# A change to a kernel

A Trainium2 kernel in raw Bass. Each change is traced through the code before it is run; then its result is given, and at the end why.

## The inputs

From the reference program:

~~~python
D_MODEL = 1024
BATCH = 1
SEQ = 512
DEPTH = 1
HEAD_DIM = 64
Q_BLOCK = 128
NSA_Q_HEADS = 8
NSA_KV_GROUPS = 2
NSA_HPG = NSA_Q_HEADS // NSA_KV_GROUPS
CMP_BLOCK = 32
CMP_STRIDE = 16
CMP_HIDDEN = 4 * HEAD_DIM
SLC_BLOCK = 64
N_SELECT = 16
N_LOCAL_FORCED = 2
WIN = 512
DIL_PATTERNS = ((128, 1), (512, 4), (2048, 16))
DIL_HPG = 4
DIL_HEADS = DIL_HPG * len(DIL_PATTERNS)
REL_BUCKETS = 32
REL_MAX_DIST = 2048
N_HEADS_TOTAL = NSA_Q_HEADS + DIL_HEADS
D_FF = 2816
EPS = 1e-6
NEG = -1e30
BIG = 1e30
NSA_Q_W = NSA_Q_HEADS * HEAD_DIM
NSA_KV_W = NSA_KV_GROUPS * HEAD_DIM
DIL_W = DIL_HEADS * HEAD_DIM
PROJ_WIDTHS = (NSA_Q_W, NSA_KV_W, NSA_KV_W, NSA_KV_W, NSA_KV_W, NSA_KV_W, NSA_KV_W,
               3 * NSA_Q_HEADS, DIL_W, DIL_W, DIL_W, D_MODEL, D_MODEL)
PROJ_WIDTH = sum(PROJ_WIDTHS)
BRANCH_A_W = NSA_Q_W
BRANCH_B_W = DIL_HPG * HEAD_DIM
kernel_name = "hybrid_nsa_dilated_macaron_block"
_drawn_inputs = setup_inputs
def setup_inputs(seed: int = 0) -> dict:
    key = jax.random.key(seed)
    ks = jax.random.split(key, 24)
    def w(k, shape, fan_in):
        return jax.random.normal(k, shape, jnp.float32) * fan_in ** -0.5
    def gain(k):
        return 1.0 + 0.05 * jax.random.normal(k, (DEPTH, D_MODEL), jnp.float32)
    L = DEPTH
    return {
        "x": jax.random.normal(ks[0], (BATCH, SEQ, D_MODEL), jnp.float32),
        "ffn1_norm_pre": gain(ks[1]),
        "ffn1_w_gu": w(ks[2], (L, D_MODEL, 2 * D_FF), D_MODEL),
        "ffn1_w_down": w(ks[3], (L, D_FF, D_MODEL), D_FF),
        "ffn1_norm_post": gain(ks[4]),
        "mix_norm_pre": gain(ks[5]),
        "w_in": w(ks[6], (L, D_MODEL, PROJ_WIDTH), D_MODEL),
        "cmp_pos_k": 0.1 * jax.random.normal(ks[7], (L, CMP_BLOCK, HEAD_DIM), jnp.float32),
        "cmp_w1_k": w(ks[8], (L, CMP_BLOCK * HEAD_DIM, CMP_HIDDEN), CMP_BLOCK * HEAD_DIM),
        "cmp_w2_k": w(ks[9], (L, CMP_HIDDEN, HEAD_DIM), CMP_HIDDEN),
        "cmp_pos_v": 0.1 * jax.random.normal(ks[10], (L, CMP_BLOCK, HEAD_DIM), jnp.float32),
        "cmp_w1_v": w(ks[11], (L, CMP_BLOCK * HEAD_DIM, CMP_HIDDEN), CMP_BLOCK * HEAD_DIM),
        "cmp_w2_v": w(ks[12], (L, CMP_HIDDEN, HEAD_DIM), CMP_HIDDEN),
        "w_branch_nsa": w(ks[13], (L, BRANCH_A_W, D_MODEL), BRANCH_A_W),
        "w_branch_dil": w(ks[14], (L, BRANCH_B_W, D_MODEL), BRANCH_B_W),
        "w_out": w(ks[15], (L, D_MODEL, D_MODEL), D_MODEL),
        "mix_norm_post": gain(ks[16]),
        "ffn2_norm_pre": gain(ks[17]),
        "ffn2_w_gu": w(ks[18], (L, D_MODEL, 2 * D_FF), D_MODEL),
        "ffn2_w_down": w(ks[19], (L, D_FF, D_MODEL), D_FF),
        "ffn2_norm_post": gain(ks[20]),
        "rel_bias": 0.1 * jax.random.normal(ks[21], (REL_BUCKETS, N_HEADS_TOTAL), jnp.float32),
    }
def setup_inputs(seed=0):
    import zlib
    import numpy as np
    out = dict(_drawn_inputs(seed))
    spreads = {}
    factors = {'cmp_pos_k': 5.941, 'ffn2_norm_post': 3.745}
    for name, (base, spread) in spreads.items():
        noise = np.random.default_rng([zlib.crc32(name.encode()), seed]).standard_normal(out[name].shape)
        drawn = base * np.exp(spread * noise) if base else spread * noise
        out[name] = __import__('jax').numpy.asarray(drawn.astype(out[name].dtype))
    for name, factor in factors.items():
        out[name] = (out[name] * factor).astype(out[name].dtype)
    return out
~~~

## The kernel

This version passes the check below. Parts that the changes do not touch are left out, as marked.

~~~python
import math
import concourse.bass as bass
import numpy as np
from concourse import mybir
F32 = mybir.dt.float32
F32R = mybir.dt.float32r
ALU = mybir.AluOpType
ACT = mybir.ActivationFunctionType
AX_X = mybir.AxisListType.X
P = 128
S, D, F = 512, 1024, 2816
NT = S // P
KD = D // P
KF = F // P
HD = 64
NSA_H, NSA_G, HPG = 8, 2, 4
DIL_H, SLOTS = 12, 4
CB, CS = 32, 16
NCMP = (S - CB) // CS + 1
CPAD = 32
# ... lines 21 to 24 left out
BIGGEST = 3e38
# ... lines 26 to 34 left out
NSA_W = 640
CMP_W = 1024
D0_W = 384
D12_W = 256
NSA_AT, CMP_AT = 0, NSA_W
D0_AT = CMP_AT + CMP_W
D1_AT = D0_AT + D0_W
D2_AT = D1_AT + D12_W
TAB_W = D2_AT + D12_W
CMP_ZERO = CB - 1 + CS * (CPAD - 1)
W = 2048
UP, DOWN = KF, KF // 2
# ... lines 47 to 53 left out
BNSA = BDIL + 1
OUT = BNSA + 2
FFN2 = OUT + 4
# ... lines 57 to 103 left out
def layer_kernel(nc, x, g1_pre, w1_gu, w1_down, g1_post, gm_pre, w_in, pos_k, cw1_k, cw2_k,
# ... lines 105 to 109 left out
    K = 1024
    ARENA = 207 * K
    base = (nc.sbuf_base + 31) // 32 * 32
    nc.alloc_sbuf_tensor("arena", [P, ARENA], mybir.dt.uint8)
    def at(name, offset, shape, dt=F32):
        return nc.alloc_sbuf_tensor_at(name, [P] + shape, dt, offset=base + offset)
    xres = at("xres", 0, [KD, S])
    xn_hi = at("xn_hi", 16 * K, [KD, S], F32R)
    xn_lo = at("xn_lo", 32 * K, [KD, S], F32R)
# ... lines 119 to 121 left out
    R = 96 * K
    Y = R + 88 * K
    SM = Y + 16 * K
    hT_hi = at("hT_hi", R, [KF * S], F32R)
    hT_lo = at("hT_lo", R + 44 * K, [KF * S], F32R)
    ysb = at("ysb", Y, [KD, S])
    silu_g = at("silu_g", Y, [2, S])
    h_f32 = at("h_f32", Y + 4 * K, [2, S])
    sq_ffn = at("sq_ffn", 32 * K, [S])
# ... lines 131 to 136 stand in the diff
    qn = at("qn", R, [4, S])
    kv4 = at("kv4", R + 8 * K, [4, S])
    qd = at("qd", R + 16 * K, [6, S])
    kd = at("kd", R + 28 * K, [6, S])
    v_all = at("v_all", R + 40 * K, [NT, D])
    bias_d0 = at("bias_d0", R + 56 * K, [SLOTS, DIL_KEYS])
    bias_d12 = at("bias_d12", R + 60 * K, [8, P])
    bias_cT = at("bias_cT", R + 64 * K, [NSA_G, S])
    o_dil = at("o_dil", R + 68 * K, [3, 4, SLOTS, HD])
# ... lines 146 to 183 left out
    o = [SM]
    def small(name, shape, dt=F32):
        t = at(name, o[0], shape, dt)
        o[0] += (4 * int(np.prod(shape)) + 31) // 32 * 32
        assert o[0] <= ARENA
# ... lines 189 to 194 stand in the diff
    ones = small("ones", [P])
    eps = small("eps", [1])
    gains = small("gains", [6, KD])
# ... lines 198 to 200 left out
    posT = small("posT", [2, 16])
# ... lines 202 to 209 left out
    ps = nc.alloc_psum_tensor("ps", [P, 8, S], F32)
    vec_dram = nc.dram_tensor("bias_by_distance", [20, TAB_W], F32, kind="Internal").ap()
    rep_n = nc.dram_tensor("bias_rows_sparse", [P, NSA_H, NSA_W], F32, kind="Internal").ap()
    rep_d0 = nc.dram_tensor("bias_rows_dense", [P, SLOTS, D0_W], F32, kind="Internal").ap()
    rep_d1 = nc.dram_tensor("bias_rows_strided4", [P, SLOTS, D12_W], F32, kind="Internal").ap()
    rep_d2 = nc.dram_tensor("bias_rows_strided16", [P, SLOTS, D12_W], F32, kind="Internal").ap()
    rep_c = nc.dram_tensor("bias_rows_compressed", [CPAD, NSA_H, CMP_W], F32, kind="Internal").ap()
    st_dram = nc.dram_tensor("dilated_stats", [S, 16], F32, kind="Internal").ap()
    c_dram = nc.dram_tensor("dilated_weights", [S, 8], F32, kind="Internal").ap()
# ... lines 219 to 224 stand in the diff
    consts, vec_mm, vec_copied, vec_stored = sem("consts"), sem("vec_mm"), sem("vec_copied"), sem("vec_stored")
    tab_ready, rows_stored = sem("tab_ready"), sem("rows_stored")
    xT_done = sem("xT_done")
    act_read, dve_read = sem("act_read"), sem("dve_read")
    h_ready, hhi_ready, hlo_ready = sem("h_ready"), sem("hhi_ready"), sem("hlo_ready")
    y_done, y_squared, y_summed = sem("y_done"), sem("y_squared"), sem("y_summed")
    ss_done, sd_ready, rstd_ready, rb_ready = sem("ss_done"), sem("sd_ready"), sem("rstd_ready"), sem("rb_ready")
    x_scaled, x_new, x_new_pool, x_squared = sem("x_scaled"), sem("x_new"), sem("x_new_pool"), sem("x_squared")
    u_ready, xhi_ready, xlo_ready, xlo_pool = sem("u_ready"), sem("xhi_ready"), sem("xlo_ready"), sem("xlo_pool")
    oT_done, o_copied, out_stored = sem("oT_done"), sem("o_copied"), sem("out_stored")
    biases_loaded, bias_n_loaded, cmp_loaded = sem("biases_loaded"), sem("bias_n_loaded"), sem("cmp_loaded")
    wg_loaded, wg_hi_ready, wg_lo_ready = sem("wg_loaded"), sem("wg_hi_ready"), sem("wg_lo_ready")
    gn_done, gates_ready = sem("gn_done"), sem("gates_ready")
    pairs_loaded, blk_ready, bhi_ready, blo_ready = [sem("pair_k_loaded"), sem("pair_v_loaded")], sem("blk_ready"), sem("bhi_ready"), sem("blo_ready")
    hid_ready, c2_done, kc_ready = sem("hid_ready"), sem("c2_done"), sem("kc_ready")
    hidT_done, hidT_ready, g_row_ready, gT_done = sem("hidT_done"), sem("hidT_ready"), sem("g_row_ready"), sem("gT_done")
    s_done, s_biased, p_ready, pT_done, pT_ready, o_read = (
        sem("s_done"), sem("s_biased"), sem("p_ready"), sem("pT_done"), sem("pT_ready"), sem("o_read"))
    yc_ready = sem("yc_ready")
    stats_stored, stats_loaded, e_in, e_ready, c_ready, c_stored, c_loaded = (
        sem("stats_stored"), sem("stats_loaded"), sem("e_in"), sem("e_ready"), sem("c_ready"), sem("c_stored"), sem("c_loaded"))
    w2_loaded = sem("w2_loaded")
    cT_gains = sem("gains_transposed")
    gains_ready = sem("gains_ready")
    o_nsa_read = sem("o_nsa_read")
    pv_done = sem("pv_done")
    odil_scaled, ydT_done, yd_summed, ydhi_ready, ydlo_ready = (
        sem("odil_scaled"), sem("ydT_done"), sem("yd_summed"), sem("ydhi_ready"), sem("ydlo_ready"))
# ... lines 253 to 263 left out
    def stat_dil(row):
        _, j, t, _ = row
        g, slot = j // SLOTS, j % SLOTS
# ... lines 267 to 276 left out
    def paired_views(dst, c):
        out = []
        for h in range(2):
            to = dst[:, c % 2, :].rearrange("p (k h g d) -> p k h g d", h=2, g=2, d=HD)[:, :, h]
# ... lines 281 to 283 left out
    def y_event(p, m):
        if p == 1:
            return (w_used, OUT + m // 2 + 1) if m % 2 else (y_done, KD - 1 + m // 2 + 1)
# ... lines 287 to 293 stand in the diff
        return x_new, (m + 1 if r == 0 else KD + KD // 2 * (r - 1) + m // 2 + 1)
    def square_of(p, m):
        return acc if m == 0 else sq if m % 2 else sq_mix if p == 1 else sq_ffn
    def b_event(m):
        return (b_done, m + 1) if m < KD - 1 else (w_used, BDIL + 1)
    def a_event(m):
        return (a_done, m + 1 - m // 4) if m % 4 < 3 else (w_used, BNSA + m // 4 + 1)
    ALL = DIL + CMP + NSA
    NU = len(ALL)
    block = nc.Block()
    with block:
        @block.sync
        def _(sp):
            for t in range(NT):
                sp.dma_start(x_tok[:, t, :], x[t * P:t * P + P, :]).then_inc(x_loaded[t], 16)
            def load(i, c, first, second):
                if not (isinstance(i, int) and 2 * i + c < 2):
                    sp.wait_ge(lo_ready, 2 * i + (c - 1))
                for dst, src in (first, second):
                    sp.dma_start(dst, src).then_inc(raw_loaded[c % 2], 16)
# ... lines 314 to 324 left out
            def load_cols(n, w, c0):
                v = view(n, 256)
                src = by_k(w[:, c0:c0 + 256])
# ... lines 328 to 360 left out
            for i in range(2):
                v, src = view(BNSA + i, S), by_k(w_bn[:, i * S:i * S + S])
# ... lines 363 to 372 left out
        def _(pool):
            pool.memset(ident[:, :], 0.0).then_inc(consts, 1)
# ... lines 375 to 378 left out
            pool.affine_select(out=ident[:, :], in_=ident[:, :], compare_op=ALU.not_equal, fill=1.0,
                               base=0, pattern=[[-1, P]], channel_multiplier=1).then_inc(consts, 1)
            pool.affine_select(out=valid[:, :], in_=valid[:, :], compare_op=ALU.is_ge, fill=0.0,
                               base=-(CB - 1), pattern=[[0, 1]], channel_multiplier=1).then_inc(consts, 1)
            pool.dma_start(tab[0:BUCKETS, :], rel).then_inc(small_loaded, 16)
            pool.dma_start(onehot_sb[0:BUCKETS + 1, :], onehot).then_inc(small_loaded, 16)
            def add_y(r):
# ... lines 386 to 396 stand in the diff
            for dst, head, at0 in ((rep_n, 0, NSA_AT), (rep_d0, NSA_H, D0_AT), (rep_d1, NSA_H + SLOTS, D1_AT),
                                   (rep_d2, NSA_H + 2 * SLOTS, D2_AT), (rep_c, 0, CMP_AT)):
                rows, heads, width = dst.shape
                src = bass.AP(tensor=vec_dram.tensor, offset=head * TAB_W + at0,
                              ap=[[0, rows], [TAB_W, heads], [1, width]])
                pool.dma_start(dst, src).then_inc(rows_stored, 16)
            pool.wait_ge(rows_stored, 80)
            def spread(rows, step, first, width):
# ... lines 405 to 411 stand in the diff
                pool.dma_start(dst, w2.rearrange("(c p) d -> p c d", p=P)).then_inc(w2_loaded, 16)
            pool.dma_start(bias_d0[:, :, :], spread(rep_d0, 1, P - 1, DIL_KEYS)).then_inc(biases_loaded, 16)
            pool.dma_start(bias_d12[:, 0:4, :], spread(rep_d1, 1, P - 1, P)).then_inc(biases_loaded, 16)
            pool.dma_start(bias_d12[:, 4:8, :], spread(rep_d2, 1, P - 1, P)).then_inc(biases_loaded, 16)
            for g in range(NSA_G):
                for h in range(HPG):
                    src = bass.AP(tensor=rep_c.tensor, offset=(g * HPG + h) * CMP_W + CMP_ZERO - (CB - 1),
                                  ap=[[NSA_H * CMP_W - CS, CPAD], [1, S]])
                    pool.dma_start(bias_cT[h * CPAD:(h + 1) * CPAD, g, :], src).then_inc(cmp_loaded, 16)
            for i, (pair, chunk_ready) in enumerate(((pair_k, act_read), (pair_v, dve_read))):
                pool.wait_ge(chunk_ready, PAIR_PROJ + 3 if i == 0 else 3)
                if i == 0:
                    pool.wait_ge(xhi_ready, 2 * KD)
                for g in range(NSA_G):
                    src = kv4[g * HD:g * HD + HD, i, :]
                    pool.dma_start(pair[0:HD, g, :], src).then_inc(pairs_loaded[i], 16)
                    pool.dma_start(pair[HD:P, g, 0:S - 1], src[:, 1:S]).then_inc(pairs_loaded[i], 16)
            pool.wait_ge(s_done, NDU)
            pool.dma_start(bias_n[:, :, :], spread(rep_n, 1, P - 1, S)).then_inc(bias_n_loaded, 16)
# ... lines 431 to 444 left out
            for g in range(3):
                for r in range(4):
                    c = e_n[:, 0, r, :] if g == 0 else c_p[:, r, g - 1, :]
# ... lines 448 to 454 stand in the diff
            def hi(i, c, paired=False):
                act.wait_ge(raw_loaded[c % 2], 32 * i + 32 * (c // 2 + 1))
                if not (isinstance(i, int) and 2 * i + c < 2):
                    act.wait_ge(w_used, 2 * i + (c - 1))
                for dst, src in paired_views(ring_hi, c) if paired else [(ring_hi[:, c % 2, :], ring_raw[:, c % 2, :])]:
                    e = act.activation(dst, src, ACT.Copy)
                e.then_inc(hi_ready, 1)
            def hi_halves(n):
                act.wait_ge(raw_loaded[n % 2], 32 * (n // 2 + 1))
                act.wait_ge(w_used, n - 1)
                for half, done in ((slice(0, W // 2), hi_half), (slice(W // 2, W), hi_ready)):
                    act.activation(ring_hi[:, n % 2, half], ring_raw[:, n % 2, half], ACT.Copy).then_inc(done, 1)
            def root(i):
                act.wait_ge(ss_done, i)
                act.activation(sd[:, :], ps[:, 4 if i % 2 else 6, 0:S:P], ACT.Sqrt, scale=1.0 / D,
                               bias=eps[:, :]).then_inc(sd_ready, 1)
# ... lines 471 to 486 stand in the diff
                act.wait_ge(*y_event(p, m))
                if m >= 3:
                    act.wait_ge(y_summed, 7 * p + m - 2)
                act.activation(square_of(p, m)[:, :], ps[:, m, :], ACT.Square).then_inc(y_squared, 1)
# ... lines 491 to 504 stand in the diff
                    for c in range(5):
                        act.wait_ge(vec_mm, c + 1)
                        w = min(S, TAB_W - c * S)
                        act.activation(bias_vec[0:20, c * S:c * S + w], ps[0:20, 4 + c % 2, 0:w], ACT.Copy,
                                       scale=-1.0).then_inc(vec_copied, 1)
                with act.Fori(1, UP // 2) as i:
                    for u in range(2):
                        up(i, u)
                n = base + UP + 2
# ... lines 514 to 522 left out
            for i, g in enumerate((g1_pre, g1_post, gm_pre, gm_post, g2_pre, g2_post)):
                act.dma_start(gains_row[i * KD:i * KD + KD, :], g.rearrange("(m p) -> m p", p=P)).then_inc(gains_loaded, 16)
            for i, pos in enumerate((pos_k, pos_v)):
                act.dma_start(gains_row[6 * KD + 16 * i:6 * KD + 16 * i + 16, :],
                               pos.rearrange("(l e) d -> l (e d)", e=2)).then_inc(gains_loaded, 16)
            warm_root()
            for t in range(NT):
                act.wait_ge(x_loaded[t], 16)
                act.activation(ysb[:, 2 * t:2 * t + 2, :].rearrange("p a b -> p (a b)"), x_tok[:, t, :], ACT.Square,
                               accum_out=x_ss[:, t:t + 1]).then_inc(x_sums, 1)
# ... lines 533 to 542 stand in the diff
                    dst = dst.rearrange("p (r l) -> p l r", r=4)
                    src = src.rearrange("p (l r) -> p l r", r=4)
                act.activation(dst, src, ACT.Copy, scale=scale).then_inc(act_read, 1)
            for i in range(NPROJ):
                n = PROJ + i
                act.wait_ge(w_used, n + 1)
                src = ps[:, 2 * (n % 2), :]
                if i < 2:
                    take(qn[:, 2 * i, :], src, -SCALE, False)
# ... lines 552 to 558 left out
                if i == 1:
                    act.wait_ge(wg_loaded, 16)
                    act.activation(wg_hi[:, :, :], wg_raw[:, :, :], ACT.Copy).then_inc(wg_hi_ready, 1)
                if i in (6, 8):
                    act.wait_ge(blk_ready, 2 if i == 6 else 4)
                    act.activation((kb_hi if i == 6 else vb_hi)[:, :, :], blk[:, :, :], ACT.Copy).then_inc(bhi_ready, 1)
            for i in range(NV):
                n = MIX + 2 * i
                act.wait_ge(w_used, n + 1)
                hi_halves(n + 2)
                act.activation(v_all[:, 0:2, 256 * i:256 * i + 256],
                               ps[:, 2 * ((MIX + i) % 2), :].rearrange("p (t c) -> p t c", c=256), ACT.Copy).then_inc(act_read, 1)
# ... lines 571 to 577 left out
            def exps(u):
# ... lines 579 to 587 left out
                for row in ALL[u]:
                    c1 = c0 + P * len(row[3])
                    least, den = stats_of(u)(row)
                    e = act.activation(p_sb[:, u % 2, c0:c1], s_sb[:, u % 2, c0:c1], ACT.Exp, bias=least,
                                       scale=-1.0, accum_out=den)
                    c0 = c1
                e.then_inc(p_ready, 1)
            def take_o(u):
                act.wait_ge(pv_done, u + 1)
                _, j, r0, _ = ALL[u][0]
                rows = len(ALL[u])
                act.activation(o_dil[:, j // SLOTS, r0:r0 + rows, j % SLOTS, :],
                               heads2(ps[:, 5 + u % 2, 0:HD * rows]), ACT.Copy).then_inc(o_read, 1)
            for u in range(NU):
# ... lines 602 to 604 left out
                if u == N0 + 8:
                    act.wait_ge(e_in, 1)
                    act.activation(e_n[:, :, :, :], e_n[:, :, :, :], ACT.Exp, scale=-1.0).then_inc(e_ready, 1)
            act.wait_ge(y_nsa_ready, 1)
            for i in range(NGATE):
                n = GATE + i
                act.wait_ge(w_used, n + 1)
                for c in range(2):
                    e = act.activation(sig[:, 2 * i + c, :], ps[:, 2 * (n % 2) + c, :], ACT.Sigmoid)
                e.then_inc(act_read, 1)
                hi(0, n + 2)
                if i == 4:
                    for c in range(2):
                        act.wait_ge(yd_summed, 3 * (c + 1))
                        act.activation(yd_hi[:, c, :], yd[:, c, :], ACT.Copy).then_inc(ydhi_ready, 1)
                if i == 6:
                    for c in range(4):
                        act.wait_ge(ynT_done, c + 1)
                        act.activation(yn_hi[:, c, :], ps[:, 4 + c, :], ACT.Copy).then_inc(ynhi_ready, 1)
            hi(0, BDIL + 2)
            for i in range(2):
                for m in range(4 * i, 4 * i + 4):
                    act.wait_ge(merged, m + 1)
                    act.activation(xn_hi[:, m, :], mrg[:, m % 2, 1, :], ACT.Copy).then_inc(mhi_ready, 1)
                hi(0, BNSA + i + 2)
            for i in range(4):
                take_y(1, 2 * i)
                take_y(1, 2 * i + 1)
# ... lines 633 to 640 stand in the diff
                act.activation(o_tok[:, :, m * P:m * P + P], ps[:, m % 4, :].rearrange("p (t c) -> p t c", c=P),
                               ACT.Copy).then_inc(o_copied, 1)
        @block.vector
        def _(dve):
            chained = [0]
            def chain(instruction):
                chained[0] += 1
                instruction.then_inc(dve_chain, 1)
                dve.wait_ge(dve_chain, chained[0])
            def lo(i, c, paired=False):
                dve.wait_ge(hi_ready, 2 * i + (c + 1))
                whole = [(ring_lo[:, c % 2, :], ring_raw[:, c % 2, :])]
                rounded = [ring_hi[:, c % 2, :]]
                if paired:
                    whole, rounded = paired_views(ring_lo, c), [dst for dst, _ in paired_views(ring_hi, c)]
                for (dst, src), r in zip(whole, rounded):
                    e = dve.tensor_tensor(dst, src, f32(r), ALU.subtract)
                e.then_inc(lo_ready, 1)
            def lo_halves(n, count):
                for half, ready, at in ((slice(0, W // 2), hi_half, count), (slice(W // 2, W), hi_ready, n + 1)):
                    dve.wait_ge(ready, at)
                    e = dve.tensor_tensor(ring_lo[:, n % 2, half], ring_raw[:, n % 2, half], f32(ring_hi[:, n % 2, half]), ALU.subtract)
                e.then_inc(lo_ready, 1)
            def invert(i):
# ... lines 665 to 689 stand in the diff
                        dve.scalar_tensor_tensor(out=ysb[:, m, :], in0=ysb[:, m, :], scalar=gains[:, g, m:m + 1],
                                                 in1=ps[:, 5, :], op0=ALU.mult, op1=ALU.mult).then_inc(x_scaled, 1)
                    if m % 2:
# ... lines 693 to 711 stand in the diff
                    dve.wait_ge(vec_stored, 16)
                with dve.Fori(1, UP // 2) as i:
                    for u in range(2):
                        up(i, u)
                n = base + UP + 2
                lo(0, n)
                with dve.Fori(0, (DOWN - 3) // 2) as i:
                    for u in range(1, 3):
                        lo(i, n + u)
                if p == 0:
                    lo(0, PROJ, paired=True)
                for m in range(1, KD):
                    sum_y(p, m)
                add_y(p, g)
            dve.memset(tab[BUCKETS:BUCKETS + 1, :], -MASKED).then_inc(tab_ready, 1)
            for m in range(KD):
                if m == 2:
                    dve.wait_ge(sd_ready, 1)
# ... lines 730 to 746 stand in the diff
            chain(dve.memset(vc_diag[:, :, :], 0.0))
            chain(dve.memset(kc_pad[:, :, :], 0.0))
            def take(dst, src, scale, strided):
                if strided:
                    dst = dst.rearrange("p (r l) -> p l r", r=4)
                    src = src.rearrange("p (l r) -> p l r", r=4)
                dve.tensor_scalar(dst, src, scale, None, ALU.mult).then_inc(dve_read, 1)
            def blocks(i, pair):
# ... lines 755 to 760 left out
                for g in range(NSA_G):
                    src = pair[:, g, :].rearrange("p (n l) -> p l n", l=CS)
                    for half in range(2):
                        dst = blk[:, 8 * half:8 * half + 8, g * CPAD:g * CPAD + NCMP]
# ... lines 765 to 768 left out
            for i in range(NPROJ):
                n = PROJ + i
                dve.wait_ge(w_used, n + 1)
                src = ps[:, 2 * (n % 2) + 1, :]
# ... lines 773 to 807 left out
            for g in range(NSA_G):
                rows = slice(g * HD, g * HD + HD)
                dve.tensor_copy(kc_pad[rows, g, :], ps[rows, 5, g * CPAD:g * CPAD + CPAD])
            for h in range(HPG):
                rows = slice(h * CPAD, (h + 1) * CPAD)
# ... lines 813 to 821 left out
            def add_bias(u):
# ... lines 823 to 835 left out
                for row in ALL[u]:
                    c1 = c0 + P * len(row[3])
                    least, _ = stats_of(u)(row)
                    e = dve.tensor_tensor_reduce(out=s_sb[:, u % 2, c0:c1], in0=ps[:, u % 3, c0:c1], in1=bias_of(row),
                                                 scale=1.0, scalar=BIGGEST, op0=ALU.add, op1=ALU.min, accum_out=least)
# ... lines 841 to 929 left out
            for i in range(NGATE):
                if i != 3:
                    lo(0, GATE + i + 2)
                if i == 3:
                    for c in range(2):
                        for g in range(3):
                            dve.wait_ge(ydT_done, 3 * c + g + 1)
                            src = ps[:, 4 + (3 * c + g) % 4, :]
                            if g == 0:
                                dve.tensor_copy(yd[:, c, :], src).then_inc(yd_summed, 1)
                            else:
                                dve.wait_ge(yd_summed, 3 * c + g)
                                dst = yd[:, c, :].rearrange("p (l r) -> p r l", r=4)
# ... lines 943 to 945 left out
                if i == 4:
                    for c in range(2):
                        dve.wait_ge(ydhi_ready, c + 1)
                        dve.tensor_tensor(yd_lo[:, c, :], yd[:, c, :], f32(yd_hi[:, c, :]), ALU.subtract).then_inc(ydlo_ready, 1)
                if i == 6:
                    for c in range(4):
                        dve.wait_ge(ynhi_ready, c + 1)
                        dve.tensor_tensor(yn_lo[:, c, :], ps[:, 4 + c, :], f32(yn_hi[:, c, :]), ALU.subtract).then_inc(ynlo_ready, 1)
            dve.wait_ge(act_read, PAIR_FFN2)
            for m in range(KD):
                dve.wait_ge(*b_event(m))
                dve.tensor_tensor(sig[:, KD + m, :], sig[:, KD + m, :], ps[:, 4 + m % 4, :], ALU.mult).then_inc(b_gated, 1)
            lo(0, BDIL + 2)
            for m in range(KD):
# ... lines 960 to 962 left out
                dve.tensor_tensor(mrg[:, m % 2, 0, :], sig[:, m, :], ps[:, m % 4, :], ALU.mult).then_inc(a_gated, 1)
                dve.wait_ge(a_gated, m + 1)
                dve.tensor_tensor(mrg[:, m % 2, 1, :], mrg[:, m % 2, 0, :], sig[:, KD + m, :], ALU.add).then_inc(merged, 1)
                for done in ([m - 1] if m else []) + ([m] if m == KD - 1 else []):
                    dve.wait_ge(mhi_ready, done + 1)
                    dve.tensor_tensor(xn_lo[:, done, :], mrg[:, done % 2, 1, :], f32(xn_hi[:, done, :]),
                                      ALU.subtract).then_inc(mlo_ready, 1)
                if m % 4 == 3:
                    lo(0, BNSA + m // 4 + 2)
            for i in range(4):
                for m in (2 * i, 2 * i + 1):
                    if m:
# ... lines 975 to 990 stand in the diff
                        for i, (a, b) in enumerate(MODES):
                            e = pe.matmul(ps[:, 2 * slot + c, :], part(a, slot, k * 256 + c * P, P), xn[b][:, k, :],
                                          start=(k == 0 and i == 0), stop=(k == KD - 1 and i == 2))
                e.then_inc(w_used, 1)
            def keep_warm(n, bank):
                for _ in range(n):
                    pe.matmul(ps[:, bank, 0:P], ident[:, :], ident[:, :], start=True, stop=True)
            def column_sums(bank, src, first, last):
                for t in range(NT):
                    e = pe.matmul(ps[:, bank, t * P:t * P + P], src[:, t * P:t * P + P], ones[:, :],
                                  start=(first and t == 0), stop=last, skip_group_check=True)
                return e
            def spread_rstd(i, bank, warm):
                keep_warm(warm, 6 if i == 0 else 3)
                pe.wait_ge(rstd_ready, i + 1)
                for t in range(NT):
# ... lines 1007 to 1019 stand in the diff
                spread_rstd(2 * p + 1, 5, 3)
                keep_warm(8, 3)
            def ffn(base, pair0, h0, p, norm):
# ... lines 1023 to 1036 stand in the diff
                                e = pe.matmul(ps[:, m, :], part(a, n0 % 2, kk * D + m * P, P), hT[b][:, at_k],
                                              start=(start and kk == 0 and q == 0), stop=(stop and kk == 1 and q == 2),
                                              skip_group_check=True)
                        if stop and m < KD - 1:
                            e.then_inc(y_done, 1)
                    e.then_inc(w_used, 1)
                for u in range(2):
                    up(0, u)
                if p == 0:
                    pe.wait_ge(small_loaded, 32)
                    pe.wait_ge(tab_ready, 1)
                    for c in range(5):
                        if c >= 2:
                            pe.wait_ge(vec_copied, c - 1)
# ... lines 1051 to 1056 left out
                pe.wait_ge(hlo_ready, h0 + UP - 2)
                if p == 0:
                    pe.wait_ge(vec_copied, 5)
# ... lines 1060 to 1064 left out
                pe.wait_ge(hlo_ready, h0 + UP)
                down(0, DOWN - 1, stop=True)
                norm_y(p)
            pe.wait_ge(consts, 6)
# ... lines 1069 to 1074 stand in the diff
                    if m == 0:
# ... lines 1076 to 1087 stand in the diff
                    pe.wait_ge(act_read, 2 * i + (PAIR_PROJ + u - 1))
                    pe.wait_ge(dve_read, 2 * i + (u - 1))
                cols_step((PROJ + u) % 2, 1 if isinstance(i, int) and i == 0 and u == 0 else None)
# ... lines 1091 to 1095 left out
            def compress(i):
# ... lines 1097 to 1107 left out
                e.then_inc(w_used, 1)
            for i in range(NV):
# ... lines 1110 to 1112 left out
                pe.wait_ge(act_read, PAIR_PROJ + NPROJ + i - 1)
# ... lines 1114 to 1154 left out
            def operands(row):
                before, after = widen(row)
                kind, h, t, keys = row
                if kind[0] == "d":
                    rows = slice((h % 2) * HD, (h % 2) * HD + HD)
# ... lines 1160 to 1162 left out
                else:
                    g = h // HPG
                    rows = slice(g * HD, g * HD + HD)
# ... lines 1166 to 1279 left out
            for m in range(KD):
# ... lines 1281 to 1286 left out
                e.then_inc(b_done if m < KD - 1 else w_used, 1)
            pe.wait_ge(act_read, PAIR_FFN2)
            for m in range(KD):
# ... lines 1290 to 1298 left out
                e.then_inc(a_done if m % 4 < 3 else w_used, 1)
            pe.wait_ge(b_gated, KD)
            for i in range(4):
# ... lines 1302 to 1306 left out
                for k, c in order:
                    if i == 0 and c == 0:
                        pe.wait_ge(mlo_ready, k + 1)
                    for q, (a, b) in enumerate(MODES):
                        e = pe.matmul(ps[:, 2 * i + c, :], part(a, n % 2, k * 256 + c * P, P), xn[b][:, k, :],
                                      start=(k == 0 and q == 0), stop=(k == KD - 1 and q == 2))
# ... lines 1313 to 1319 stand in the diff
                if m >= 4:
                    pe.wait_ge(o_copied, m - 3)
                for t in range(NT):
                    e = pe.transpose(ps[:, m % 4, t * P:t * P + P], xres[:, m, t * P:t * P + P], ident[:, :])
# ... lines 1324 to 1340 left out
        args.append(nc.dram_tensor(name, a.shape, mybir.dt.from_np(a.dtype), kind="ExternalInput").ap())
# ... lines 1342 to 1345 left out
~~~

## The check

Each version is built for the chip and then run in the instruction-level simulator with its race detector on. The run must end, and the outputs must be finite and agree with the reference within bounds. A version can fail by a data race, a semaphore race, a deadlock, NaN or inf, wrong values, a read of memory that it has not written, or a refusal by the build. The simulator fills memory that was never written with NaN and refuses most reads of bytes that still belong to an earlier tile.

## Change 1, to the kernel above

~~~diff
--- before.py
+++ after.py
@@ -131,6 +131,7 @@
     sq_mix = at("sq_mix", R, [S])
     x_tok = at("x_tok", R, [NT, D])
     gains_row = at("gains_row", R + 16 * K, [P])
+    x_sq = at("x_sq", R + 28 * K, [KD, S])
     onehot_sb = at("onehot_sb", R + 56 * K, [TAB_W])
     bias_vec = at("bias_vec", R + 68 * K, [TAB_W])
     o_tok = at("o_tok", R, [NT, D])
@@ -189,6 +190,7 @@
         return t
     sq = small("sq", [S])
     acc = small("acc", [S])
+    rb = at("rb", SM, [S])
     hid_k = at("hid_k", SM, [2, 64])
     hid_v = at("hid_v", SM + 2 * K, [2, NSA_G, HPG, CPAD])
     ident = small("ident", [P])
@@ -219,6 +221,7 @@
     sem = lambda name: nc.alloc_semaphore(name)
     raw_loaded = [sem("raw_loaded0"), sem("raw_loaded1")]
     hi_half = sem("hi_half")
+    g_scaled, up_scaled, x_summed = sem("g_scaled"), sem("up_scaled"), sem("x_summed")
     hi_ready, lo_ready, w_used = sem("hi_ready"), sem("lo_ready"), sem("w_used")
     x_loaded = [sem(f"x_loaded{t}") for t in range(NT)]
     small_loaded, gains_loaded, x_sums = sem("small_loaded"), sem("gains_loaded"), sem("x_sums")
@@ -287,7 +290,9 @@
         first, end = (0, PROJ) if p == 0 else (KD - 1 + 4, STEPS)
         return (y_done, first + m + 1) if m < KD - 1 else (w_used, end)
     def xlo_event(r, m):
-        return xlo_pool if m % 2 else xlo_ready, KD // 2 * r + m // 2 + 1
+        if r == 1:
+            return (xlo_pool, m // 2 + 1) if m % 2 else (xlo_ready, KD + m // 2 + 1)
+        return xlo_ready, m + 1 if r == 0 else KD + KD // 2 + m + 1
     def x_event(r, m):
         if r and m % 2:
             return x_new_pool, KD // 2 * (r - 1) + m // 2 + 1
@@ -386,26 +391,22 @@
                 for m in range(1, KD, 2):
                     pool.wait_ge(x_scaled, KD * (r - 1) + m + 1)
                     pool.tensor_tensor(xres[:, m, :], xres[:, m, :], ysb[:, m, :], ALU.add).then_inc(x_new_pool, 1)
-            def split_norm(r):
+            def split_norm():
                 for m in range(1, KD, 2):
-                    pool.wait_ge(xhi_ready, KD * r + m + 1)
+                    pool.wait_ge(xhi_ready, KD + m + 1)
                     pool.tensor_tensor(xn_lo[:, m, :], ysb[:, m, :], f32(xn_hi[:, m, :]), ALU.subtract).then_inc(xlo_pool, 1)
-            split_norm(0)
-            pool.wait_ge(vec_copied, 5)
-            pool.dma_start(vec_dram, bias_vec[0:20, :]).then_inc(vec_stored, 16)
-            pool.wait_ge(vec_stored, 16)
-            for dst, head, at0 in ((rep_n, 0, NSA_AT), (rep_d0, NSA_H, D0_AT), (rep_d1, NSA_H + SLOTS, D1_AT),
-                                   (rep_d2, NSA_H + 2 * SLOTS, D2_AT), (rep_c, 0, CMP_AT)):
-                rows, heads, width = dst.shape
-                src = bass.AP(tensor=vec_dram.tensor, offset=head * TAB_W + at0,
-                              ap=[[0, rows], [TAB_W, heads], [1, width]])
-                pool.dma_start(dst, src).then_inc(rows_stored, 16)
-            pool.wait_ge(rows_stored, 80)
+            def sum_squares():
+                for m in range(1, KD):
+                    pool.wait_ge(x_squared, KD + m + 1)
+                    if m > 1:
+                        pool.wait_ge(x_summed, m - 1)
+                    pool.tensor_tensor(acc[:, :], x_sq[:, 0, :] if m == 1 else acc[:, :], x_sq[:, m, :],
+                                       ALU.add).then_inc(x_summed, 1)
             def spread(rows, step, first, width):
                 n, heads, w = rows.shape
                 return bass.AP(tensor=rows.tensor, offset=first, ap=[[heads * w - step, n], [w, heads], [1, width]])
             add_y(1)
-            split_norm(1)
+            split_norm()
             pool.wait_ge(w_used, PROJ)
             pool.dma_start(wg_raw[:, :, :], by_k(w_in[:, GN:GN + 24])).then_inc(wg_loaded, 16)
             for dst, w2 in ((w2k[:, :, 0, :], cw2_k), (w2k[:, :, 1, :], cw2_k), (w2v[:, :, :], cw2_v)):
@@ -448,7 +449,7 @@
                     pool.tensor_tensor(o_dil[:, g, r, :, :], o_dil[:, g, r, :, :],
                                        c.unsqueeze(2).broadcast_to([P, SLOTS, HD]), ALU.mult).then_inc(odil_scaled, 1)
             add_y(2)
-            split_norm(2)
+            sum_squares()
             add_y(3)
         @block.scalar
         def _(act):
@@ -471,16 +472,20 @@
             def warm_root():
                 act.wait_ge(consts, 6)
                 act.activation(warm[:, :], eps[:, :], ACT.Sqrt, scale=1.0 / D, bias=eps[:, :])
-            def split_norm(r):
+            def split_norm():
+                for m in range(KD):
+                    act.wait_ge(*x_event(1, m))
+                    act.activation(ysb[:, m, :], xres[:, m, :], ACT.Square).then_inc(x_squared, 1)
+                root(2)
+                for m in range(KD):
+                    act.wait_ge(u_ready, m + 1)
+                    act.activation(xn_hi[:, m, :], ysb[:, m, :], ACT.Copy).then_inc(xhi_ready, 1)
+            def round_x(r, g):
                 for m in range(KD):
                     act.wait_ge(*x_event(r, m))
-                    act.activation(ysb[:, m, :], xres[:, m, :], ACT.Square).then_inc(x_squared, 1)
-                root(2 * r)
-                round_x(r)
-            def round_x(r):
-                for m in range(KD):
-                    act.wait_ge(u_ready, KD * r + m + 1)
-                    act.activation(xn_hi[:, m, :], ysb[:, m, :], ACT.Copy).then_inc(xhi_ready, 1)
+                    act.activation(xn_hi[:, m, :], xres[:, m, :], ACT.Copy, scale=gains[:, g, m:m + 1]).then_inc(xhi_ready, 1)
+                    if r:
+                        act.activation(x_sq[:, m, :], xres[:, m, :], ACT.Square).then_inc(x_squared, 1)
             def take_y(p, m):
                 if m == 0:
                     warm_root()
@@ -491,14 +496,16 @@
                 act.activation(ysb[:, m, :], ps[:, m, :], ACT.Copy)
             def ffn(base, pair0, h0, p):
                 def up(i, u):
-                    slot = (base + u) % 2
-                    act.wait_ge(w_used, 2 * i + (base + u + 1))
-                    if not (isinstance(i, int) and 2 * i + u < 2):
-                        act.wait_ge(h_ready, 2 * i + (h0 + u - 1))
-                    act.activation(silu_g[:, u, :], ps[:, 2 * slot, :], ACT.Silu).then_inc(act_read, 1)
-                    hi(i, base + u + 2)
+                    act.wait_ge(g_scaled, 2 * i + (h0 + u + 1))
+                    act.activation(silu_g[:, u, :], silu_g[:, u, :], ACT.Silu).then_inc(act_read, 1)
+                    if not (isinstance(i, int) and 2 * i + u == 0):
+                        hi(i, base + u + 2)
                     act.wait_ge(h_ready, 2 * i + (h0 + u + 1))
                     act.activation(hT_hi[:, bass.ds(i * (2 * S) + u * S, S)], h_f32[:, u, :], ACT.Copy).then_inc(hhi_ready, 1)
+                hi(0, base + 1)
+                hi(0, base + 2)
+                if p:
+                    root(4)
                 for u in range(2):
                     up(0, u)
                 if p == 0:
@@ -533,10 +540,10 @@
             act.wait_ge(x_sums, NT)
             act.activation(sd[:, :], x_ss[:, :], ACT.Sqrt, scale=1.0 / D, bias=eps[:, :]).then_inc(sd_ready, 1)
             hi(0, 0)
-            hi(0, 1)
-            round_x(0)
+            act.wait_ge(gains_ready, 1)
+            round_x(0, 0)
             ffn(FFN1, 0, 0, 0)
-            split_norm(1)
+            split_norm()
             hi(0, PROJ + 1, paired=True)
             def take(dst, src, scale, strided):
                 if strided:
@@ -633,8 +640,7 @@
                 if i < 3:
                     hi(0, OUT + i + 2)
             root(3)
-            split_norm(2)
-            hi(0, FFN2 + 1)
+            round_x(2, 4)
             ffn(FFN2, PAIR_FFN2, UP, 2)
             for m in range(KD):
                 act.wait_ge(oT_done, m + 1)
@@ -665,25 +671,26 @@
                 dve.wait_ge(sd_ready, i + 1)
                 dve.reciprocal(rstd[:, :], sd[:, :]).then_inc(rstd_ready, 1)
                 dve.wait_ge(rb_ready, i + 1)
-            def split_norm(r, g):
-                if r:
-                    invert(2 * r)
-                else:
-                    dve.wait_ge(rb_ready, 1)
+            def split_norm(g):
+                invert(2)
                 for m in range(KD + 1):
                     if m < KD:
                         dve.scalar_tensor_tensor(out=ysb[:, m, :], in0=xres[:, m, :], scalar=gains[:, g, m:m + 1],
                                                  in1=ps[:, 7, :], op0=ALU.mult, op1=ALU.mult).then_inc(u_ready, 1)
                     if m % 2:
-                        dve.wait_ge(xhi_ready, KD * r + m)
+                        dve.wait_ge(xhi_ready, KD + m)
                         dve.tensor_tensor(xn_lo[:, m - 1, :], ysb[:, m - 1, :], f32(xn_hi[:, m - 1, :]),
                                           ALU.subtract).then_inc(xlo_ready, 1)
+            def lo_x(r, g, m):
+                dve.wait_ge(xhi_ready, KD * r + m + 1)
+                dve.scalar_tensor_tensor(out=xn_lo[:, m, :], in0=xres[:, m, :], scalar=gains[:, g, m:m + 1],
+                                         in1=f32(xn_hi[:, m, :]), op0=ALU.mult, op1=ALU.subtract).then_inc(xlo_ready, 1)
             def sum_y(p, m):
                 dve.wait_ge(y_squared, KD * p + m + 1)
                 if m >= 2:
                     dve.wait_ge(y_summed, 7 * p + m - 1)
                 dve.tensor_tensor(acc[:, :], acc[:, :], square_of(p, m)[:, :], ALU.add).then_inc(y_summed, 1)
-            def add_y(p, g):
+            def add_y(p, g, then=None):
                 invert(2 * p + 1)
                 for m in range(KD + 1):
                     if m < KD:
@@ -693,19 +700,37 @@
                         dve.wait_ge(x_scaled, KD * p + m)
                         dve.tensor_tensor(xres[:, m - 1, :], xres[:, m - 1, :], ysb[:, m - 1, :],
                                           ALU.add).then_inc(x_new, 1)
+                    if then and m >= 2:
+                        then(m - 2)
+                if then:
+                    then(KD - 1)
             def ffn(base, pair0, h0, p, g):
                 def up(i, u):
+                    first = isinstance(i, int) and 2 * i + u < 2
                     slot = (base + u) % 2
+                    dve.wait_ge(w_used, 2 * i + (base + u + 1))
+                    if not first:
+                        dve.wait_ge(h_ready, 2 * i + (h0 + u - 1))
+                        dve.wait_ge(hhi_ready, 2 * i + (h0 + u - 1))
+                        dve.wait_ge(hlo_ready, 2 * i + (h0 + u - 1))
+                    dve.tensor_tensor(silu_g[:, u, :], ps[:, 2 * slot, :], rb[:, :], ALU.mult).then_inc(g_scaled, 1)
+                    dve.tensor_tensor(h_f32[:, u, :], ps[:, 2 * slot + 1, :], rb[:, :], ALU.mult).then_inc(up_scaled, 1)
                     dve.wait_ge(act_read, 2 * i + (pair0 + u + 1))
-                    if not (isinstance(i, int) and 2 * i + u < 2):
-                        dve.wait_ge(hhi_ready, 2 * i + (h0 + u - 1))
-                    dve.tensor_tensor(h_f32[:, u, :], silu_g[:, u, :], ps[:, 2 * slot + 1, :],
-                                      ALU.mult).then_inc(h_ready, 1)
-                    lo(i, base + u + 2)
+                    dve.wait_ge(up_scaled, 2 * i + (h0 + u + 1))
+                    dve.tensor_tensor(h_f32[:, u, :], silu_g[:, u, :], h_f32[:, u, :], ALU.mult).then_inc(h_ready, 1)
+                    if not (first and u == 0):
+                        lo(i, base + u + 2)
                     dve.wait_ge(hhi_ready, 2 * i + (h0 + u + 1))
                     at_j = bass.ds(i * (2 * S) + u * S, S)
                     dve.tensor_tensor(hT_lo[:, at_j], h_f32[:, u, :], f32(hT_hi[:, at_j]),
                                       ALU.subtract).then_inc(hlo_ready, 1)
+                lo(0, base + 1)
+                lo(0, base + 2)
+                if p:
+                    invert(4)
+                else:
+                    dve.wait_ge(rb_ready, 1)
+                chain(dve.tensor_copy(rb[:, :], ps[:, 7, :]))
                 for u in range(2):
                     up(0, u)
                 if p == 0:
@@ -730,17 +755,21 @@
                     dve.reciprocal(rstd[:, :], sd[:, :]).then_inc(rstd_ready, 1)
                 dve.wait_ge(xT_done, m + 1)
                 dve.tensor_copy(xres[:, m, :], ps[:, m % 4, :]).then_inc(x_new, 1)
-            dve.wait_ge(cT_gains, 1)
-            chain(dve.tensor_copy(gains[:, :, :].rearrange("p a b -> p (a b)"), ps[:, 5, 0:6 * KD]))
-            dve.tensor_copy(posT[:, :, :].rearrange("p a b -> p (a b)"), ps[:, 5, 6 * KD:80])
-            for g in (1, 5):
-                e = dve.tensor_scalar(gains[:, g, :], gains[:, g, :], 0.5, None, ALU.mult)
-            chain(e)
+                if m == 3:
+                    dve.wait_ge(cT_gains, 1)
+                    chain(dve.tensor_copy(gains[:, :, :].rearrange("p a b -> p (a b)"), ps[:, 5, 0:6 * KD]))
+                    dve.tensor_copy(posT[:, :, :].rearrange("p a b -> p (a b)"), ps[:, 5, 6 * KD:80])
+                    for g in (1, 5):
+                        e = dve.tensor_scalar(gains[:, g, :], gains[:, g, :], 0.5, None, ALU.mult)
+                    e.then_inc(gains_ready, 1)
+                    dve.wait_ge(gains_ready, 1)
+            for m in range(2):
+                lo_x(0, 0, m)
             lo(0, 0)
-            lo(0, 1)
-            split_norm(0, 0)
+            for m in range(2, KD):
+                lo_x(0, 0, m)
             ffn(FFN1, 0, 0, 0, 1)
-            split_norm(1, 2)
+            split_norm(2)
             lo(0, PROJ + 1, paired=True)
             dve.wait_ge(*xlo_event(1, KD - 2))
             dve.wait_ge(*xlo_event(1, KD - 1))
@@ -975,16 +1004,16 @@
                         sum_y(1, m)
                 if i < 3:
                     lo(0, OUT + i + 2)
-            add_y(1, 3)
-            split_norm(2, 4)
-            lo(0, FFN2 + 1)
+            add_y(1, 3, lambda m: lo_x(2, 4, m))
             ffn(FFN2, PAIR_FFN2, UP, 2, 5)
         @block.tensor
         def _(pe):
             def part(kind, slot, k0, width):
                 return ring[kind][:, slot, k0:k0 + width]
-            def cols_step(slot, norm=None):
+            def cols_step(slot, norm=None, between={}):
                 for k in range(KD):
+                    if k in between:
+                        between[k]()
                     if norm is not None:
                         pe.wait_ge(*xlo_event(norm, k))
                     for c in range(2):
@@ -1007,13 +1036,16 @@
                     e = pe.matmul(ps[:, bank, t * P:t * P + P], rstd[:, t:t + 1].broadcast_to([P, P]), ident[:, :],
                                   start=True, stop=True)
                 e.then_inc(rb_ready, 1)
-            def split_norm(r):
+            def split_norm():
                 for m in range(KD):
-                    pe.wait_ge(x_squared, KD * (r - 1) + m + 1)
+                    pe.wait_ge(x_squared, m + 1)
                     e = column_sums(6, ysb[:, m, :], m == 0, m == KD - 1)
                 e.then_inc(ss_done, 1)
-                spread_rstd(2 * r, 7, 3)
+                spread_rstd(2, 7, 3)
                 keep_warm(6, 3)
+            def sum_x():
+                pe.wait_ge(x_summed, KD - 1)
+                column_sums(6, acc[:, :], True, True).then_inc(ss_done, 1)
             def norm_y(p):
                 pe.wait_ge(y_summed, 7 * p + 7)
                 column_sums(4, acc[:, :], True, True).then_inc(ss_done, 1)
@@ -1023,14 +1055,16 @@
                 def up(i, u):
                     pe.wait_ge(lo_ready, 2 * i + (base + u + 1))
                     if not (isinstance(i, int) and 2 * i + u < 2):
-                        pe.wait_ge(h_ready, 2 * i + (h0 + u - 1))
-                    cols_step((base + u) % 2, norm if isinstance(i, int) and 2 * i + u == 0 else None)
+                        pe.wait_ge(up_scaled, 2 * i + (h0 + u - 1))
+                    first = isinstance(i, int) and i == 0
+                    cols_step((base + u) % 2, norm if first and u == 0 else None,
+                              {3: sum_x, 6: lambda: spread_rstd(4, 7, 0)} if first and u == 1 and p else {})
                 def down(i, u, order=range(KD), start=False, stop=False):
                     n0 = base + UP + u
                     pe.wait_ge(lo_ready, 2 * i + (n0 + 1))
                     for m in order:
                         if start and m == 0:
-                            pe.wait_ge(h_ready, h0 + UP)
+                            pe.wait_ge(up_scaled, h0 + UP)
                         for kk in range(2):
                             at_k = bass.ds(i * (4 * S) + (2 * u + kk) * S, S)
                             for q, (a, b) in enumerate(MODES):
@@ -1069,6 +1103,9 @@
             pe.wait_ge(consts, 6)
             keep_warm(14, 6)
             for m in range(KD):
+                if m == 4:
+                    pe.wait_ge(gains_loaded, 128)
+                    pe.transpose(ps[:, 5, 0:80], gains_row[0:80, :], ident[0:80, 0:80]).then_inc(cT_gains, 1)
                 if m >= 4:
                     pe.wait_ge(x_new, m - 3)
                 for t in range(NT):
@@ -1076,12 +1113,10 @@
                         pe.wait_ge(x_loaded[t], 16)
                     e = pe.transpose(ps[:, m % 4, t * P:t * P + P], x_tok[:, t, m * P:m * P + P], ident[:, :])
                 e.then_inc(xT_done, 1)
-            pe.wait_ge(gains_loaded, 128)
-            pe.transpose(ps[:, 5, 0:80], gains_row[0:80, :], ident[0:80, 0:80]).then_inc(cT_gains, 1)
-            spread_rstd(0, 7, 8)
-            keep_warm(30, 6)
+            spread_rstd(0, 7, 0)
+            keep_warm(8, 6)
             ffn(FFN1, 0, 0, 0, 0)
-            split_norm(1)
+            split_norm()
             def proj(i, u):
                 pe.wait_ge(lo_ready, 2 * i + (PROJ + u + 1))
                 if not (isinstance(i, int) and i == 0):
@@ -1313,7 +1348,6 @@
                     if k == KD - 1:
                         e.then_inc(w_used if c else y_done, 1)
             norm_y(1)
-            split_norm(2)
             ffn(FFN2, PAIR_FFN2, UP, 2, 2)
             for m in range(KD):
                 pe.wait_ge(*x_event(3, m))
~~~

### Trace

1. Hunks in order.
 - 131: new view `x_sq`, 16 KiB at R+28K.
 - 189: new view `rb` at SM, 2 KiB, over `sq`.
 - 219: semaphores `g_scaled`, `up_scaled`, `x_summed`.
 - 287: `xlo_event` counts per round.
 - 386: Pool `split_norm` is reduced to round 1; `split_norm(0)`, the `vec_dram` store, the five `rep_*` fills and the waits on `vec_copied`, `vec_stored`, `rows_stored` go; `sum_squares` comes in.
 - 448: Pool's `split_norm(2)` becomes `sum_squares()`.
 - 471, 491, 533, 633: ACT `round_x` from `xres` and gains, `up` in place on `silu_g`, `hi` order.
 - 665, 693, 730, 975: DVE `lo_x`, `add_y(then)`, `up` with `rb`, gains at m == 3.
 - 975 to 1313: PE `between`, `sum_x`, `up_scaled` waits, gains transpose at m == 4, fewer warmers.

2. Startup, PE and DVE. At m = 4 PE waits `gains_loaded, 128`, transposes into bank 5 and increments `cT_gains`, then waits `x_new, 1`. DVE at m = 3 waits `cT_gains, 1` after four `x_new` increments. Could these two block each other? PE's gains transpose stands before its wait on `x_new`, and transposes 0 to 3 need no `x_new`, so both proceed. The gains copy goes through `chain`, the last scaling carries `gains_ready`, and ACT waits `gains_ready, 1` before `round_x(0, 0)` reads `gains[:, 0, ...]`. The gains bytes are written before both readers.

3. Round 0 split. ACT waits `x_event(0, m)`, that is `x_new >= m + 1`, and writes `xn_hi[m]`; DVE `lo_x` waits `xhi_ready, m + 1` and writes `xn_lo[m]` with `xlo_ready` m + 1. PE's first `cols_step` waits `xlo_event(0, k)` = (`xlo_ready`, k + 1), for k = 0 up to 7: values 1 to 8, all given by DVE. `scalar_tensor_tensor` has SBUF inputs and a `[P, 1]` scalar, all starting at partition 0, and is legal. Pool's `split_norm(0)` is no longer needed for this.

4. Ring order around the first two up steps. ACT: `hi(0, 0)`, the rounds, `hi(0, 1)`, `hi(0, 2)`; the last waits `w_used, 1`. PE's step 0 needs `lo_ready, 1` from DVE's `lo(0, 0)` and the eight `xlo_ready`. DVE's order is `lo_x` 0 and 1, `lo(0, 0)`, `lo_x` 2 to 7, `lo(0, 1)`, `lo(0, 2)`. Can `lo(0, 2)`, waiting `hi_ready, 3`, starve PE? Step 0 has everything before it, so `w_used` reaches 1 and ACT gives the third `hi_ready`. No cycle here.

5. `rb`. PE runs `spread_rstd(0, 7, 0)` on `rstd_ready, 1`, which DVE gives at m = 2; DVE waits `rb_ready, 1` and copies bank 7 with `chain`. The copy completes before `up` reads `rb`. The bytes are those of `sq`; ACT writes `sq` only in `take_y`, after `y_event`, which lies behind the down matmuls, whose first step waits `up_scaled, h0 + UP` at m == 0. That wait covers the last `rb` read.

6. `up(0, 0)`: DVE waits `w_used, 1`, reads banks 0 and 1, increments `g_scaled` and `up_scaled` to 1. ACT waits `g_scaled, 1`, writes `silu_g[0]`, `act_read` 1. DVE waits `act_read, 1` and `up_scaled, 1`, `h_ready` 1. ACT writes `hT_hi`, DVE then `hT_lo`. `up(0, 1)`: `w_used, 2`; ACT's `hi(0, 3)` waits `w_used, 2` and comes before `h_ready, 2`, which DVE gives before `lo(0, 3)`. Values agree, and both engines leave the first pair.

7. What follows on DVE at p == 0? The hunk ends with `if p == 0:` and the next printed line is `dve.wait_ge(vec_stored, 16)`. Who raises `vec_stored`? In the version before it was `pool.dma_start(vec_dram, bias_vec[0:20, :]).then_inc(vec_stored, 16)` on Pool. That line is marked removed, and no added line in any hunk names `vec_stored`. ACT still produces `bias_vec` with `vec_copied` 1 to 5, and PE waits `vec_copied, 5`, but nothing stores it.

8. Could the store have moved rather than gone? The added Pool lines are only the new `split_norm` and `sum_squares`; ACT, DVE and PE additions hold no `dma_start`. Some unchanged SP and ACT lines are left out, yet being unchanged they held no replacement for a line that stood beside them. The printed lines leave `vec_stored` at 0 while DVE wants 16.

9. Consequences. DVE never enters `Fori(1, UP // 2)`, so `up_scaled` stays at 2. PE in the loop at i = 1, u = 0 passes `up_scaled, 1`; at u = 1 it needs `lo_ready, 4` and `up_scaled, 2`, both given. At i = 2, u = 0 it needs `up_scaled, 3`, besides `lo_ready, 5`, neither of which comes. ACT at its first loop trip waits `g_scaled, 3`. Pool's `add_y(1)` waits `x_scaled`, which DVE gives only after the FFN. SP stops on `lo_ready`. Every engine stands still.

10. The other part of the loss: `rep_n`, `rep_d0`, `rep_d1`, `rep_d2`, `rep_c` get no writer, while Pool still reads them into `bias_d0`, `bias_d12`, `bias_cT`, `bias_n`. That would be a read of never written DRAM, but these DMAs stand after `add_y(1)`, which is never passed. So it is not reached first.

11. Remaining places. FFN2: `lo_x(2, 4, m)` counts `xhi_ready` from 17, and round 2's `xlo_event` starts at KD + 4 + 1 = 13, after 8 in round 0 and 4 even ones in round 1. `xlo_pool` is 4 in round 1 with m // 2 + 1. Both agree. `sum_squares` waits `x_squared` from KD + 2, with `x_summed` up to 7; `sum_x` waits 7, and ACT's `root(4)` waits `ss_done, 4`, after rounds 1, 2 and 3 gave three. `x_sq` covers the `hT_hi` columns from step 14 on, rewritten only after `rb_ready`, which lies behind `x_summed, 7`.

12. Could a race come before the hang? Bank 5's reads by DVE (gains, `posT`) precede PE's vector-table matmuls, since PE first passed `rb`-dependent and `lo_ready` waits given later by DVE. `silu_g` lies over `ysb[0:2]`, written by ACT's sums; DVE's write follows `xhi_ready`, which ACT raises after waiting `x_sums, NT`. No earlier fault found in the printed lines.

13. Weighing: the wait on `vec_stored` without any increment is certain on every schedule and is met in the first FFN, ahead of the unwritten `rep_*` tables. The forecast is that the kernel stops in a deadlock.

Verdict before the run: it deadlocks (chance of passing: 3 in 100).

### Result

The version deadlocked.

~~~text
DeadlockException: Deadlock detected!
simulate(): machine quiescent with 14 timeline(s) still parked — deadlock:
  The program has branches, so an instruction said to be still to come may never run.
  Core 0: DVE is stuck at I-1498 (RegisterMove, just after kernel.py:725): vec_stored (Sem119) is 0 and must be >= 16. Nothing found on this core adds to it.
  Core 0: ACT is stuck at I-618 (Activation, kernel.py:500): g_scaled (Sem103) is 2 and must be >= 3. DVE I-1512 (TensorTensor, kernel.py:716) would add 1, but comes 5 instructi
~~~

## Trying a fix

Step 7 found this fault: DVE waits for `vec_stored` (0, needs 16). ACT's `g_scaled` shortfall, 2 against 3, follows; the message is cut there. The removed Pool block must return whole, since step 10's five `rep_*` tables lost their writers too; its old place precedes `add_y(1)`.

~~~diff
--- before.py
+++ after.py
@@ -403,4 +403,14 @@
                     pool.tensor_tensor(acc[:, :], x_sq[:, 0, :] if m == 1 else acc[:, :], x_sq[:, m, :],
                                        ALU.add).then_inc(x_summed, 1)
+            pool.wait_ge(vec_copied, 5)
+            pool.dma_start(vec_dram, bias_vec[0:20, :]).then_inc(vec_stored, 16)
+            pool.wait_ge(vec_stored, 16)
+            for dst, head, at0 in ((rep_n, 0, NSA_AT), (rep_d0, NSA_H, D0_AT), (rep_d1, NSA_H + SLOTS, D1_AT),
+                                   (rep_d2, NSA_H + 2 * SLOTS, D2_AT), (rep_c, 0, CMP_AT)):
+                rows, heads, width = dst.shape
+                src = bass.AP(tensor=vec_dram.tensor, offset=head * TAB_W + at0,
+                              ap=[[0, rows], [TAB_W, heads], [1, width]])
+                pool.dma_start(dst, src).then_inc(rows_stored, 16)
+            pool.wait_ge(rows_stored, 80)
             def spread(rows, step, first, width):
                 n, heads, w = rows.shape
~~~

ACT raises `vec_copied` to 5 before its loop, so Pool stores `bias_vec`, `vec_stored` reaches 16 and DVE enters its loop before `hT_lo` covers those bytes. Five fills give `rows_stored` 80 before any table is read. None of this waits on the later loop, so no cycle arises. What remains is a fault in the new `rb`, `x_sq` or `sum_x` code that the hang hid; the printed counts agree, which makes a pass likely. Chance of passing: 88 in 100.

The patched version passed the check.

The pass confirms that the returned block supplies `vec_stored` and writes the `rep_*` tables before Pool reads them; the patched version was not run on a chip. It cures the fault and adds no order beyond what the kernel above had. Nothing that the change set out to do is given up: round 0's split stays off Pool. The printed lines show no other place to mend, and the change's new hunks passed only together.

## Why change 1 failed

The deciding rule comes from the code and the message: a wait needs an increment somewhere. Before the change, Pool's store raised the semaphore for DVE and itself, right after `split_norm(0)`, ahead of every table read. A chip would hang too, since the Trainium skill's page on debugging hangs lists an unsatisfiable set of semaphore waits as a usual cause.

The trace in hindsight. The forecast of a deadlock was right. Step 7 decided it by asking who raises `vec_stored`, and step 8 closed the possibility that the store had moved.

One reason in step 12 is false: in the printed lines PE passes no `rb`-dependent wait before the first vector-table matmul on bank 5 (c = 1; `vec_copied` is waited for only from c = 2), since `up(0, 0)` and `up(0, 1)` skip the `up_scaled` wait and `rstd_ready` 1 is given at m = 2, before the gains copy. The `lo_ready` waits, which DVE satisfies after its reads of bank 5, carry that ordering.

Step 9's counts recompute: ACT wants `g_scaled` 3 on its first loop trip, and PE passes `up_scaled` 1 and 2 at i = 1 and wants 3 at i = 2. Step 8 argued past left-out lines; `Nothing found on this core adds to it` settles that doubt. Step 12 partly rested on left-out matmul lines.

The second fault, in step 10 (`rep_*` tables with no writer), lay behind the hang, and the restored block in the patched version mends it too. The pass also bears out the conclusions of steps 2 to 6 and step 11, as far as the simulator goes.

To carry over. When a change removes a helper call and the lines beside it on one engine, list every `then_inc` and every buffer write in the removed lines, and search all engines for waits and reads that still depend on them.
